# A change to a kernel

A Trainium2 kernel in Tile. Each change is traced through the code before it is run; then its result is given, and at the end why.

## The inputs

From the reference program:

~~~python
D_MODEL = 2048
BATCH = 1
SEQ = 512
DEPTH = 1
DEC_BATCH = 8
DEC_SEQ = 8
PAST_LEN = 1024
PAGE_SIZE = 128
N_RET_HEADS = 8
RET_DK = 128
RET_DV = 128
RET_CHUNK = 128
ROPE_BASE = 10000.0
N_DIFF_HEADS = 8
DIFF_D = 64
DIFF_DV = 2 * DIFF_D
Q_BLOCK = 128
N_BUCKETS = 32
MAX_EXACT = N_BUCKETS // 2
MAX_DISTANCE = 128
N_MEM = 256
N_XHEADS = 4
X_HEAD_DIM = 128
D_FF = -(-8 * D_MODEL // (3 * 256)) * 256
RMS_EPS = 1e-6
RET_W = N_RET_HEADS * RET_DV
DIFF_W = N_DIFF_HEADS * DIFF_DV
MIX_WIDTH = RET_W + DIFF_W
IN_COLS = (N_RET_HEADS * RET_DK, N_RET_HEADS * RET_DK, RET_W, RET_W,
           N_DIFF_HEADS * 2 * DIFF_D, N_DIFF_HEADS * 2 * DIFF_D, DIFF_W)
D_IN = sum(IN_COLS)
IN_SPLITS = tuple(int(v) for v in np.cumsum(IN_COLS)[:-1])
kernel_name = 'hymba_retention_diffattn_decoder_step'
~~~

The reference program's inputs, by name, type and shape:

~~~text
x_prompt: float32 [1, 512, 2048]
x_sample: float32 [8, 8, 2048]
cache_k: float32 [1, 80, 128, 8, 128]
cache_v: float32 [1, 80, 128, 8, 128]
state_ret: float32 [1, 8, 8, 128, 128]
cache_mem_k: float32 [1, 8, 256, 4, 128]
cache_mem_v: float32 [1, 8, 256, 4, 128]
page_table: int32 [8, 8]
mem_prompt: float32 [1, 256, 2048]
rel_bias: float32 [32, 8]
norm_pre_mix: float32 [1, 2048]
norm_post_mix: float32 [1, 2048]
norm_pre_x: float32 [1, 2048]
norm_post_x: float32 [1, 2048]
norm_pre_ffn: float32 [1, 2048]
norm_post_ffn: float32 [1, 2048]
norm_mem: float32 [1, 2048]
w_in: float32 [1, 2048, 7168]
w_out: float32 [1, 2048, 2048]
ret_gn: float32 [1, 1024]
diff_gn: float32 [1, 1024]
lam_q1: float32 [1, 64]
lam_k1: float32 [1, 64]
lam_q2: float32 [1, 64]
lam_k2: float32 [1, 64]
w_xq: float32 [1, 2048, 512]
w_xk: float32 [1, 2048, 512]
w_xv: float32 [1, 2048, 512]
w_xo: float32 [1, 512, 2048]
w_gate: float32 [1, 2048, 5632]
w_up: float32 [1, 2048, 5632]
w_down: float32 [1, 5632, 2048]
~~~

## The kernel

This version passes the check below. Parts that the changes do not touch are left out, as marked.

~~~python
import math
from contextlib import ExitStack
from types import SimpleNamespace
import numpy as np
import concourse.bacc as bacc
import concourse.bass as bass
import concourse.tile as tile
from concourse import mybir
from concourse._compat import with_exitstack
from concourse.bass_utils import run_bass_kernel_spmd
from concourse.masks import make_identity
F32 = mybir.dt.float32
# ... lines 13 to 18 left out
PSUM = bass.MemoryType.PSUM
DRAM = bass.MemoryType.DRAM
P = 128
D = 2048
KT = D // P
TP, NB, TS = 512, 8, 8
NS = NB * TS
T = TP + NS
# ... lines 27 to 41 left out
def step_kernel(ctx: ExitStack, tc: tile.TileContext, a: dict, o: dict):
    nc = tc.nc
    V, S, G, TE, SY = nc.vector, nc.scalar, nc.gpsimd, nc.tensor, nc.sync
    def act(out, in_, func, **kw):
        S.activation(out, in_, func, **kw)
    cp = ctx.enter_context(tc.tile_pool(name="cp", bufs=1))
    wp = ctx.enter_context(tc.tile_pool(name="wp", bufs=2))
    tg = ctx.enter_context(tc.tile_pool(name="tg", bufs=5))
    ap_ = ctx.enter_context(tc.tile_pool(name="acts", bufs=1))
    dp = ctx.enter_context(tc.tile_pool(name="dp", bufs=1, space=DRAM))
# ... lines 52 to 59 left out
    mixd = dp.tile([KT, P, T], F32, name="mixd")
    x1d = dp.tile([KT, P, T], F32, name="x1d")
    x2d = dp.tile([KT, P, T], F32, name="x2d")
    fd = dp.tile([FT, P, T], F32, name="fd")
# ... lines 64 to 69 left out
    def wraw(src, name, n=1024):
        raw = wp.tile([P, 1024], F32, tag="wraw", name=f"wr_{name}", bufs=3)
# ... lines 72 to 74 left out
        hi = wp.tile([P, 1024], F32R, tag="whi", name=f"wh_{name}")[:, :n]
# ... lines 76 to 92 left out
        whi, wlo = w
# ... lines 94 to 96 left out
    def dpair(name):
        t = pd.tile([P, 2, 512], F32, tag="d", name=name)
# ... lines 99 to 115 left out
    def gemm_group(src, xs, evacs, name, order, prep, prs=None, pre=None, raw=None):
# ... lines 117 to 119 left out
        for c in range(KT // 2):
# ... lines 121 to 124 left out
            for i in (2 * c, 2 * c + 1):
                k = order[i]
                for j in range(nb):
                    wi = 2 * j + i - 2 * c
                    mm3(prs[j][0], (ws[0][:, wi, :], ws[1][:, wi, :]), xs[k], i == 0, i == KT - 1)
# ... lines 130 to 142 left out
    def bcast_rstd(accs, out, n, width, tag, bk=None, dve=True):
        accs = accs if isinstance(accs, list) else [accs]
        bk = bk or bank
        cw = next(c for c in (128, 96, 64) if width % c == 0)
# ... lines 147 to 160 left out
        if dve:
            V.tensor_tensor(
                out[:cw].rearrange("p (c j) -> p c j", j=cw),
                ident[:cw, :cw].unsqueeze(1).to_broadcast([cw, nch, cw]),
                r[:cw, :nch].unsqueeze(2).to_broadcast([cw, nch, cw]),
# ... lines 166 to 183 left out
    def slot(i, name, dtype=F32):
        pool = ap_ if i < 32 else spool["s2"]
        return pool.tile([P, T], dtype, tag=SL[i], name=name)
    acts = [None] * KT
    def new_act(k, nm):
        hi, lo = slot(k, f"{nm}h{k}", F32R), slot(16 + k, f"{nm}l{k}", F32R)
        acts[k] = xhalves(hi, lo)
        return hi, lo
    NAT = list(range(KT))
    def opslot(op, st):
        return op * 8 + st
# ... lines 195 to 199 left out
    def strassen_env(fp, fbank):
        ops = [[None] * 8 for _ in range(7)]
        hx = [None] * KT
        xgs = [None] * KT
# ... lines 204 to 206 left out
        def mkpair(oh, ol, st, src, e0, e1):
            hi = slot(opslot(oh, st), f"oph{oh}_{st}", F32R)
            lo = slot(opslot(ol, st), f"opl{ol}_{st}", F32R)
# ... lines 210 to 213 left out
        def put_x(k, y, gain):
            st = k % 8
            xg = slot(opslot(OBH if k < 8 else OBL, st), f"xg{k}")
            act(xg, y, AF.Copy, scale=gain)
            xgs[k] = xg
            if k < 8:
                p0 = hl(slot(opslot(O11, st), f"op11_{st}", F32R))
# ... lines 221 to 249 left out
        def strassen(b0, b1, nm):
# ... lines 251 to 257 left out
                for st in range(8):
                    for i, (wx, xi) in enumerate(((0, 0), (0, 1), (1, 0))):
                        TE.matmul(
                            bk[:, :HN],
                            w[wx][:, st, :],
                            ops[op][st][xi],
                            start=first and st == 0 and i == 0,
                            stop=st == 7 and i == 2,
                            skip_group_check=True,
                        )
            def ctmp(name):
                return fp.tile([P, HN], F32, tag="ctmp", name=f"{name}{nm}", bufs=4)
            a11 = wraw(b0[0], f"a11{nm}")
            prod(X, wsplit3(a11, f"p1{nm}"), O11, True)
            p1 = ctmp("p1")
            act(p1, X[:, :HN], AF.Copy)
            yield None
            t0, t1 = t576(f"c0{nm}"), t576(f"c1{nm}")
            a21 = raw2(f"a21{nm}", b1[0])
            a22 = wraw(b1[1], f"a22{nm}")
            s1 = raw2(f"s1{nm}")
            V.tensor_tensor(s1, a21, a22, ALU.add)
            V.tensor_tensor(a21, a11, a21, ALU.subtract)
            V.tensor_tensor(a11, s1, a11, ALU.subtract)
            prod(Y, wsplit3(a11, f"p6{nm}"), OT2, True)
            u2 = ctmp("u2")
            V.tensor_tensor(u2, Y[:, :HN], p1, ALU.add)
            a12 = raw2(f"a12{nm}", b0[1])
            prod(X, wsplit3(a12, f"p2{nm}"), O21, False)
            act(t0[:, :HN], X[:, :HN], AF.Copy)
            V.tensor_tensor(a12, a12, a11, ALU.subtract)
            prod(Y, wsplit3(a21, f"p7{nm}"), OT3, False)
            u3 = ctmp("u3")
            V.tensor_tensor(u3, Y[:, :HN], p1, ALU.add)
            prod(Z, wsplit3(s1, f"p5{nm}"), OT1, True)
            V.tensor_tensor(t1[:, HN:], Z[:, :HN], u3, ALU.add)
            prod(Y, wsplit3(a22, f"p4{nm}"), OT4, False)
            V.tensor_tensor(t1[:, :HN], Y[:, :HN], p1, ALU.add)
            prod(Z, wsplit3(a12, f"p3{nm}"), O22, False)
            V.tensor_tensor(t0[:, HN:], Z[:, :HN], u2, ALU.add)
            yield t0, t1
        return SimpleNamespace(ops=ops, hx=hx, w2=w2, put_x=put_x, build_t=build_t, strassen=strassen)
    with ExitStack() as pha:
        cA = pha.enter_context(tc.tile_pool(name="cA", bufs=1))
        rstd = cA.tile([P, T], F32, name="rstd")
        qd = dp.tile([8, P, T], F32, name="qd")
# ... lines 304 to 310 stand in the diff
        pf1 = ph1.enter_context(tc.tile_pool(name="pf1", bufs=8, space=PSUM))
        def fb1(name):
            return pf1.tile([P, 512], F32, tag="f", name=name)
        e1 = strassen_env(fa, fb1)
        acc = fa.tile([P, T], F32, name="acc0")
        def prep_x(k):
            xk = t576(f"x{k}")
            SY.dma_start(xk, a["xT"][k])
            e1.put_x(k, xk, gains[:, GPM + k : GPM + k + 1])
            if k == 0:
                act(acc, xk, AF.Square)
            else:
                act(xk, xk, AF.Square)
                G.tensor_tensor(acc, acc, xk, ALU.add)
        inr = [t576(f"inr{j}") for j in range(4)]
        gemm_group(
            a["w_in_g"],
            e1.hx,
            [lambda _: None] * 4,
            "in",
            SO,
            prep_x,
            prs=[apair(f"in{j}", fb1) for j in range(4)],
            raw=inr,
        )
        for i in range(3):
            S.dma_start(rawd[i], inr[i])
        for st in range(8):
            e1.build_t(st)
        lamv = cA.tile([64, 4], F32, name="lamv")
        SY.dma_start(lamv, a["lam"])
        lamp = cA.tile([64, 2], F32, name="lamp")
        V.tensor_tensor(lamp, lamv[:, 0:2], lamv[:, 2:4], ALU.mult)
        lps = fb1("lps")
        TE.matmul(lps[:, :2], ones[:64], lamp, start=True, stop=True)
        lame = cA.tile([P, 2], F32, name="lame")
        act(lame, lps[:, :2], AF.Exp)
        ncoef = cA.tile([P, 2], F32, name="ncoef")
        G.memset(ncoef[:, 0:1], 1.0)
        V.tensor_tensor(ncoef[:, 1:2], lame[:, 1:2], lame[:, 0:1], ALU.subtract)
        V.tensor_scalar(ncoef[:, 1:2], ncoef[:, 1:2], -LAM_INIT, None, ALU.add)
        dgn = cA.tile([P, 8], F32, name="dgn")
        V.tensor_scalar(dgn, gains[:, GDIF : GDIF + 8], 1.0 - LAM_INIT, None, ALU.mult)
        pti = e1.w2("pti")[:, :64].bitcast(I32)
        SY.dma_start(pti, a["page_table"].to_broadcast([P, NB * NPG]))
        ptf = e1.w2("ptf")[:, :64]
        V.tensor_copy(ptf, pti)
        io = cA.tile([P, 1], I32, name="io")
        G.iota(io, pattern=[[0, 1]], base=0, channel_multiplier=1)
        iof = cA.tile([P, 1], F32, name="iof")
        V.tensor_copy(iof, io)
        idx = cA.tile([P, NB * NPG], U32, name="idx")
        V.tensor_scalar(idx, ptf, float(P), iof, ALU.mult, ALU.add)
        rb33 = cA.tile([33, 8], F32, name="rb33")
        SY.dma_start(rb33[:32], a["rel_bias"])
        G.memset(rb33[32:33, :], NEG)
        ohp = e1.w2("ohp")[:33, :BW]
        SY.dma_start(ohp, a["oh_p"])
        biasd = [dp.tile([P, BW], F32, name=f"biasd{h}") for h in range(8)]
        br8d = dp.tile([8, BW], F32, name="br8d")
        def prep_bias():
            row = e1.w2("brow")[:8, :BW]
            p0, p1 = fb1("bp0"), fb1("bp1")
            TE.matmul(p0[:8], rb33, ohp[:, :512], start=True, stop=True)
            TE.matmul(p1[:8, : BW - 512], rb33, ohp[:, 512:], start=True, stop=True)
            act(row[:, :512], p0[:8], AF.Copy)
            act(row[:, 512:], p1[:8, : BW - 512], AF.Copy)
            SY.dma_start(br8d, row)
            for h in range(8):
                SY.dma_start(biasd[h], br8d[h : h + 1, :].to_broadcast([P, BW]))
        rb4 = cA.tile([P, 8], F32, name="rb4")
        SY.dma_start(rb4, a["rel_bias4"])
        msel = cA.tile([P, 2, 16], F32, name="msel")
        SY.dma_start(msel, a["msel"])
        newm = cA.tile([P, 8], F32, name="newm")
        SY.dma_start(newm, a["newm"])
        selp = e1.w2("selp")[:, :128]
        SY.dma_start(selp, a["selp"])
# ... lines 389 to 395 stand in the diff
            act(t, t, AF.Silu)
            S.dma_start(gd[h], t)
        def fin_in(b, t):
            h = b % 8
            if b >= 48 or 40 <= b < 48:
                V.tensor_tensor(t, t, rstd, ALU.mult)
                S.dma_start(o["vT" if b >= 48 else "kT"][h], t)
            elif b >= 32:
                V.scalar_tensor_tensor(t, t, 0.125, rstd, ALU.mult, ALU.mult)
                S.dma_start(qd[h], t)
            elif b >= 24:
                gate_out(h, t)
            else:
                S.dma_start(rawd[RAW[b]], t)
        units = [(32 + h, 40 + h) for h in range(8)] + [(48 + 2 * i, 49 + 2 * i) for i in range(4)]
        units += [(25, 26), (27, 28), (4, 5), (6, 7)]
        for n, (b0, b1) in enumerate(units):
            steps = e1.strassen(a["w_in"][b0], a["w_in"][b1], f"in{n}")
            next(steps)
            if n == 0:
                bcast_rstd(acc, rstd, D, T, "rs0", fb1, dve=False)
                gate_out(0, inr[3])
            ts = next(steps)
            if n == 1:
                prep_bias()
            for b, t in zip((b0, b1), ts):
                fin_in(b, t)
        ph1.close()
        pda = pha.enter_context(tc.tile_pool(name="pda", bufs=3, space=PSUM))
        paa = pha.enter_context(tc.tile_pool(name="paa", bufs=3, space=PSUM))
        pua = pha.enter_context(tc.tile_pool(name="pua", bufs=1, space=PSUM))
        pra = pha.enter_context(tc.tile_pool(name="pra", bufs=1, space=PSUM))
        def bank_a(name):
            return paa.tile([P, 512], F32, tag="a", name=name)
        def rbank(name):
            return pra.tile([P, 512], F32, tag="r", name=name)
        def half_block(src, xs, evac, name, order=NAT):
            ps = [None, None]
            ws = []
            for c in range(2):
                ws = wload(src[order[8 * c] // 8], f"{name}_{c}")
                for h in range(2):
                    if c == 0:
                        ps[h] = pda.tile([P, 512], F32, tag="d", name=f"{name}_{h}")
                    for i in range(8):
# ... lines 441 to 444 left out
        tA = pha.enter_context(tc.tile_pool(name="tA", bufs=2))
        def t512(name):
            return tA.tile([P, 512], F32, tag="t512", name=name, bufs=6)
        def r512(name):
            return tA.tile([P, 512], F32, tag="r512", name=name, bufs=4)
        def rsmall(name, w=2):
            return tA.tile([P, 8], F32, tag="smallr", name=name, bufs=2)[:, :w]
        def small(name, w=2):
            return tA.tile([P, 8], F32, tag="small", name=name, bufs=8)[:, :w]
        def kvt(name, w=1024):
            return tA.tile([P, 1024], F32, tag="kv", name=name, bufs=4)[:, :w]
        for st in range(8):
            t = t576(f"xh{st}")
            SY.dma_start(t[:, :HN], a["xT"][st][:, HN:])
            p1 = hl(slot(opslot(OAH, st), f"xh{st}", F32R))
# ... lines 460 to 462 left out
        qts = tA.tile([P, 8, NS], F32, name="qts", bufs=1)
        kts = tA.tile([P, 8, NS], F32, name="kts", bufs=1)
        vts = tA.tile([NS, 8, P], F32, name="vts", bufs=1)
        msb = tA.tile([P, 8, NS], F32, name="msb", bufs=1)
# ... lines 467 to 469 left out
        def prep_samples():
# ... lines 471 to 473 left out
            for g in range(2):
                pvs = sbank(f"vns{g}")
                for hh in range(4):
                    h = 4 * g + hh
                    SY.dma_start(msb[:, h, :], o["vT"][h][:, TP:])
                    TE.transpose(pvs[:NS, hh * P : (hh + 1) * P], msb[:, h, :], ident)
                V.tensor_copy(vts[:, 4 * g : 4 * g + 4, :].rearrange("p h v -> p (h v)"), pvs[:NS])
# ... lines 481 to 485 left out
        def prep_sample_bias():
            near = tA.tile([P, 512], F32, name="near", bufs=1)
            wt = tA.tile([P, 120], F32, name="wt", bufs=1)
            G.memset(wt, NEG)
            p0, p1 = bank_a("sb0"), bank_a("sb1")
            for i in range(2):
                ohs = kvt(f"ohs{i}", 520)
                SY.dma_start(ohs, a["oh_s"][i])
                lt = tA.tile([P, 8, 16], F32, tag="lt", name=f"lt{i}", bufs=1)
                V.tensor_tensor(
                    lt,
                    rb4.unsqueeze(2).to_broadcast([P, 8, 16]),
                    msel[:, i : i + 1, :].to_broadcast([P, 8, 16]),
# ... lines 499 to 504 left out
            V.tensor_tensor(wt[:, 56:64], p1[:, :8], newm, ALU.add)
            return near, wt
        def norm_rows(on, src, ss):
            act(ss, ss, AF.Sqrt, scale=1.0 / P, bias=epst)
            V.reciprocal(ss, ss)
            V.tensor_tensor(
                on.rearrange("p (c v) -> p c v", c=4),
                src.rearrange("p (c v) -> p c v", c=4),
                ss.unsqueeze(2).to_broadcast([P, 4, P]),
                ALU.mult,
            )
        def to_cols(on, nm, bk=None):
# ... lines 517 to 520 left out
        def norm_store(on, ss, dst, gcol, nm):
# ... lines 522 to 525 left out
            S.dma_start(dst, om)
        def diff_prompt(h):
            q, k, v = (tA.tile([P, TP], F32, tag=f"p{c}", name=f"p{c}{h}", bufs=1) for c in "qkv")
# ... lines 529 to 540 left out
            for qb in range(4):
# ... lines 542 to 544 left out
                for m in range(2):
# ... lines 546 to 549 left out
                    V.tensor_tensor_reduce(
                        st[:, :nk], ps[:, :nk], tb[:, 512 - nk :], 1.0, -3e38, ALU.add, ALU.max, mx[:, m : m + 1]
# ... lines 552 to 561 left out
                V.scalar_tensor_tensor(
                    pr[0][:, :nk], pr[1][:, :nk], cf[:, 1:2], pr[0][:, :nk], ALU.mult, ALU.add
# ... lines 564 to 575 left out
                sq = tA.tile([P, P], F32, tag="ssq", name=f"sq{h}_{qb}", bufs=1)
# ... lines 577 to 584 left out
        def ssmall(name, w=2):
            return tA.tile([P, 8], F32, tag="smallu", name=name, bufs=8)[:, :w]
        def sample_unit(b):
            nm = f"u{b}"
            near, wt = sbias
            pr = tA.tile([P, PAST + NS], F32, tag="sp", name=f"p{nm}", bufs=1)
            mx = ssmall(f"mx{nm}", 3)
            qz = tA.tile([P, 4, 48], F32, tag="qz", name=f"qz{nm}", bufs=2)
# ... lines 593 to 599 left out
            for c in range(2):
# ... lines 601 to 614 left out
                bias = near[:, 0:1].to_broadcast([P, 512]) if c == 0 else near
                V.tensor_tensor_reduce(
                    pr[:, c * 512 : (c + 1) * 512], ps, bias, 1.0, -3e38, ALU.add, ALU.max, mx[:, c : c + 1]
                )
            ps = sbank(f"sn{nm}")
            for e in range(2):
                for hp in range(4):
                    h = 2 * hp + e
                    TE.matmul(
                        ps[32 * hp : 32 * hp + 32, :NS],
# ... lines 625 to 630 left out
            V.tensor_tensor_reduce(
                pr[:, PAST:],
                ps[:, :NS],
# ... lines 634 to 636 left out
                ALU.add,
# ... lines 638 to 640 left out
            nmx, sm, cs = ssmall(f"nm{nm}", 1), ssmall(f"sm{nm}", 1), tA.tile([P, 64], F32, tag="cs", name=f"cs{nm}", bufs=1)
# ... lines 642 to 649 left out
            TE.matmul(ptn[:NS, :64], pr[:, PAST:], cs, start=True, stop=True)
            at = tA.tile([P, 9 * 64 + 24], F32, tag="sat", name=f"at{nm}", bufs=1)
            G.memset(at[:, 512:], 0.0)
            V.tensor_copy(at[:, :512], pt)
            V.tensor_copy(at[:NS, 512:576], ptn[:NS, :64])
# ... lines 655 to 668 left out
            ov(8, at[:NS], vts.rearrange("p h v -> p (h v)"))
            sq = tA.tile([P, P], F32, tag="ssq2", name=f"sq{nm}", bufs=1)
# ... lines 671 to 675 left out
            ob = tA.tile([P, 2, P], F32, tag="ob", name=f"ob{nm}", bufs=1)
            V.tensor_tensor(
                ob,
                po[:, : 2 * P].rearrange("p (b v) -> p b v", b=2),
                rs.unsqueeze(2).to_broadcast([P, 2, P]),
# ... lines 681 to 685 left out
            for e in range(2):
                V.tensor_tensor(
                    msb[:, e::2, b * 8 : b * 8 + 8],
                    pt2[:, e * P : (e + 1) * P].rearrange("p (h t) -> p h t", h=4)[:, :, 8 * e : 8 * e + 8],
                    dgn[:, e::2].unsqueeze(2).to_broadcast([P, 4, 8]),
                    ALU.mult,
                )
            if b == NB - 1:
                for h in range(8):
                    S.dma_start(mixd[8 + h][:, TP:], msb[:, h, :])
        NGA = 5
        omd = dp.tile([7 - NGA, P, T], F32, name="omd")
        rot = [None, None]
        scz = tA.tile([NS, NB, 32], F32, name="scz", bufs=1)
        G.memset(scz, 0.0)
        def prep_ret():
            rt = tA.tile([P, 2 * T], F32, name="rot", bufs=1)
            rot[0], rot[1] = rt[:, :T], rt[:, T:]
            SY.dma_start(rot[0], a["rotc"])
            SY.dma_start(rot[1], a["rots"])
            V.tensor_tensor(rot[0], rot[0], rstd, ALU.mult)
            V.tensor_tensor(rot[1], rot[1], rstd, ALU.mult)
        def ev_rot(dst, nm):
            def f(parts):
                t1 = t576(f"rt_{nm}")
                for ps, vw in parts:
                    V.tensor_tensor(vw(dst), ps, vw(rot[0]), ALU.mult)
                    V.tensor_tensor(vw(t1)[0:64], ps[64:128], vw(rot[1])[64:128], ALU.mult)
                    V.tensor_tensor(vw(t1)[64:128], ps[0:64], vw(rot[1])[0:64], ALU.mult)
                G.tensor_tensor(dst, dst, t1, ALU.add)
            return f
        def ret_dense(h):
            q = tA.tile([P, T], F32, tag="q", name=f"rq{h}")
            k = tA.tile([P, T], F32, tag="k", name=f"rk{h}")
            v = tA.tile([P, T], F32, tag="v", name=f"rv{h}", bufs=1)
            def block(b, ev, nm):
                if b in RAW:
                    t = t576(f"l{nm}")
                    SY.dma_start(t, rawd[RAW[b]])
                    ev([(t, lambda x: x)])
                else:
                    half_block(a["w_in"][b], acts, ev, nm, NAT if b != 1 else NAT[8:] + NAT[:8])
            block(h, ev_rot(q, f"q{h}"), f"rq{h}")
            block(8 + h, ev_rot(k, f"k{h}"), f"rk{h}")
            block(16 + h, lambda parts: evac_mul(v, parts, rstd), f"rv{h}")
            return q, k, v
        def ret_head(h, q, k, v):
            gam = 1.0 - 2.0 ** (-5.0 - h)
            cd, g8 = gam**128, gam**8
            rc = tA.tile([P, 384], F32, tag="rc", name=f"rc{h}", bufs=1)
            SY.dma_start(rc, a["retc"][h])
            s0 = tA.tile([P, NB, P], F32, tag="s0", name=f"s0_{h}", bufs=1)
            SY.dma_start(s0, a["state"][h])
            pk, pv = rbank(f"rkn{h}"), rbank(f"rvn{h}")
            for i in range(4):
                TE.transpose(pk[:, i * P : (i + 1) * P], k[:, i * P : (i + 1) * P], ident)
                TE.transpose(pv[:, i * P : (i + 1) * P], v[:, i * P : (i + 1) * P], ident)
            kn, vn = r512(f"rkn{h}"), r512(f"rvn{h}")
            V.tensor_scalar(kn, pk, kdec[:, h : h + 1], None, ALU.mult)
            act(vn, pv, AF.Copy)
            pss = rbank(f"rsn{h}")
# ... lines 747 to 756 stand in the diff
                rc[:NS, 256:320].rearrange("p (b t) -> p b t", b=NB),
                ALU.mult,
            )
            pc = rbank(f"rsc{h}")
            for i in range(4):
                cs = slice(i * P, (i + 1) * P)
                TE.matmul(pc[:, cs], k[:, cs], q[:, cs], start=True, stop=True)
            sc = r512(f"rsc{h}")
            V.tensor_tensor(
                sc.rearrange("p (c j) -> p c j", c=4),
                pc.rearrange("p (c j) -> p c j", c=4),
                rc[:, 0:128].unsqueeze(1).to_broadcast([P, 4, P]),
                ALU.mult,
            )
            qd = t576(f"qd{h}")
            G.tensor_tensor(
                qd[:, :TP].rearrange("p (c j) -> p c j", c=4),
                q[:, :TP].rearrange("p (c j) -> p c j", c=4),
                rc[:, 128:256].unsqueeze(1).to_broadcast([P, 4, P]),
                ALU.mult,
            )
            G.tensor_tensor(qd[:, TP:], q[:, TP:], rc[:, 320:384], ALU.mult)
            pst = rbank(f"rst{h}")
            for i in range(4):
                cs = slice(i * P, (i + 1) * P)
                TE.matmul(pst[:, cs], kn[:, cs], vn[:, cs], start=True, stop=True)
            st = r512(f"rst{h}")
            V.tensor_copy(st[:, 0:P], pst[:, 0:P])
            for i in range(1, 4):
                V.scalar_tensor_tensor(
                    st[:, i * P : (i + 1) * P],
                    st[:, (i - 1) * P : i * P],
                    cd,
                    pst[:, i * P : (i + 1) * P],
                    ALU.mult,
                    ALU.add,
                )
            S.dma_start(o["retp"][h], st[:, 3 * P :])
            po = rbank(f"ro{h}")
            for i in range(4):
                cs = slice(i * P, (i + 1) * P)
                TE.matmul(po[:, cs], sc[:, cs], vn[:, cs], start=True, stop=i == 0)
                if i > 0:
                    TE.matmul(po[:, cs], qd[:, cs], st[:, (i - 1) * P : i * P], start=False, stop=True)
            ss = rsmall(f"rss{h}", 4)
            on = r512(f"ron{h}")
            for i in range(4):
                sq = tA.tile([P, P], F32, tag="ssqr", name=f"rsq{h}_{i}", bufs=1)
                act(sq, po[:, i * P : (i + 1) * P], AF.Square, accum_out=ss[:, i : i + 1])
            norm_rows(on, po, ss)
            gcol = gains[:, GRET + h : GRET + h + 1]
            pt = to_cols(on, f"r{h}", rbank)
            om = t576(f"rom{h}")
            act(om[:, :TP], pt, AF.Copy, scale=gcol)
            pos = rbank(f"ros{h}")
            for g in range(2):
                pg = pos[:, g * P : (g + 1) * P]
                TE.matmul(
                    pg,
                    scz[:, 4 * g : 4 * g + 4, :].rearrange("p b c -> p (b c)"),
                    vns,
                    start=True,
                    stop=False,
                    skip_group_check=True,
                )
                for j in range(4):
                    c0 = TP + 8 * (4 * g + j) - 24
                    TE.matmul(
                        pg[32 * j : 32 * j + 32],
                        qd[:, c0 : c0 + 32],
                        s0[:, 4 * g + j, :],
                        start=False,
                        stop=True,
                        skip_group_check=True,
                    )
            rs = rsmall(f"rs{h}", 2)
            for g in range(2):
                sq = tA.tile([P, P], F32, tag="ssqr", name=f"rsqs{h}_{g}", bufs=1)
                act(sq, pos[:, g * P : (g + 1) * P], AF.Square, accum_out=rs[:, g : g + 1])
            act(rs, rs, AF.Sqrt, scale=1.0 / P, bias=epst)
            V.reciprocal(rs, rs)
            ob = r512(f"rob{h}")[:, : 2 * P]
            V.tensor_tensor(
                ob.rearrange("p (g v) -> p g v", g=2),
                pos[:, : 2 * P].rearrange("p (g v) -> p g v", g=2),
                rs.unsqueeze(2).to_broadcast([P, 2, P]),
                ALU.mult,
            )
            pt2 = rbank(f"rot{h}")
            for g in range(2):
                TE.transpose(pt2[:, g * P : (g + 1) * P], ob[:, g * P : (g + 1) * P], ident)
            act(
                om[:, TP:].rearrange("p (b t) -> p b t", b=NB),
                pt2[:, : 2 * P].rearrange("p (b c) -> p b c", b=NB)[:, :, 24:32],
# ... lines 851 to 869 stand in the diff
            if h < NGA:
                SY.dma_start(gt, gd[h])
            else:
                def ev(parts):
                    evac_mul(gt, parts, rstd)
                    act(gt, gt, AF.Silu)
                half_block(a["w_in"][24 + h], acts, ev, f"rg{h}")
                if h < 7:
                    om = t576(f"rol{h}")
                    SY.dma_start(om, omd[h - NGA])
            V.tensor_tensor(gt, gt, om, ALU.mult)
            if h == 7:
                hi, lo = new_act(7, "mx")
                split(hi, lo, gt)
            else:
                S.dma_start(mixd[h], gt)
        prep_ret()
        for h in range(8):
            r = ret_dense(h)
            diff_prompt(h)
            if h == 0:
                prep_samples()
                sbias = prep_sample_bias()
            sample_unit(h)
            om = ret_head(h, *r)
            if h < NGA:
                ret_gate(h, om)
            elif h < 7:
                S.dma_start(omd[h - NGA], om)
        for h in range(NGA, 8):
            ret_gate(h, om)
    pctx = ctx.enter_context(ExitStack())
    pd = pctx.enter_context(tc.tile_pool(name="pd", bufs=2, space=PSUM))
    pa = pctx.enter_context(tc.tile_pool(name="pa", bufs=3, space=PSUM))
    pu_ = pctx.enter_context(tc.tile_pool(name="pu", bufs=1, space=PSUM))
    bctx = ctx.enter_context(ExitStack())
    m0 = ctx.enter_context(ExitStack())
    m0p = m0.enter_context(tc.tile_pool(name="m0", bufs=1))
    yctx = ExitStack()
    yp = yctx.enter_context(tc.tile_pool(name="yp", bufs=1))
    korder = list(range(8, 16)) + list(range(8))
    def prep_mix(k):
        if k == 7:
            return
        m = t576(f"mx{k}")
# ... lines 915 to 917 left out
    def post_evac(dst, acc, g0):
        def mk(j):
            def f(parts):
# ... lines 921 to 926 left out
                if j > 0:
                    (V if j == KT - 1 else G).tensor_tensor(acc, acc, sq, ALU.add)
            return f
        return mk
    acc1 = yp.tile([P, T], F32, name="acc1")
    acc2 = m0p.tile([P, T], F32, name="acc2")
    rsb = yp.tile([P, T], F32, name="rsb")
    xr = [yp.tile([P, T], F32, tag=f"xr{k}", name=f"xr{k}") for k in range(KT)]
    mk = post_evac(lambda j: xr[j], acc1, GQM)
# ... lines 936 to 940 left out
    def prep_mem():
        for k in range(KT):
# ... lines 943 to 949 left out
            else:
                act(mt[:, NMEM : 2 * NMEM], mt[:, :NMEM], AF.Square)
                G.tensor_tensor(macc, macc, mt[:, NMEM : 2 * NMEM], ALU.add)
    mkT, mvn = [], []
    def mem_block(j):
        po = pd.tile([P, 2, 512], F32, tag="d", name=f"mem{j}")[:, 0, :NMEM]
        for kh in range(2):
            ws = wload(a["w_mem"][j, kh], f"mem{j}_{kh}")
            for k8 in range(8):
                k = kh * 8 + k8
                mm3([(po, 0)], (ws[0][:, k8, :], ws[1][:, k8, :]), mact[k], k == 0, k == KT - 1)
        t = m0p.tile([P, NMEM], F32, tag=f"mk{j}" if j < 4 else "mvt", name=f"mkv{j}")
        V.tensor_tensor(t, po, mrs, ALU.mult)
        S.dma_start(o["memT"][j], t)
        if j < 4:
            mkT.append(t)
        else:
# ... lines 967 to 969 left out
            vn = m0p.tile([P, NMEM], F32, name=f"mvn{j}")
            act(vn, pv[:, :NMEM], AF.Copy)
            mvn.append(vn)
    for j in range(2, KT):
# ... lines 974 to 980 left out
    def add_dram(y, src, direct):
        if direct:
            t = t576("xk")
            SY.dma_start(t, src)
            V.tensor_tensor(y, y, t, ALU.add)
        else:
            G.dma_start(y, src, accum_op=ALU.add)
    def prep_b1(k):
        ym = xr[k]
        y = t576(f"ym{k}")
        V.tensor_tensor(y, ym, rsb, ALU.mult)
        add_dram(y, a["xT"][k], k < 2)
        hi, lo = new_act(k, "h2")
        split(hi, lo, y, gains[:, GPX + k : GPX + k + 1])
        S.dma_start(x1d[k], y)
        if k == 0:
            act(acc2, y, AF.Square)
        else:
            act(ym, y, AF.Square)
            G.tensor_tensor(acc2, acc2, ym, ALU.add)
    rsx = m0p.tile([P, T], F32, name="rsx")
    xqs = m0p.tile([P, XH, NS + 24], F32, name="xqs")
    G.memset(xqs[:, :, NS:], 0.0)
    xq = [None] * XH
    u0 = pu_.tile([P, 512], F32, tag="u", name="xq_u")
    a0 = bank("xq_3a")
    xprs = [dpair("xq_0"), dpair("xq_1"), apair("xq_2")]
    xprs.append(
        (
            [(a0[:, :HN], 0), (u0[:, :HN], 1)],
            [(a0[:, :HN], lambda t: t[:, :HN]), (u0[:, :HN], lambda t: t[:, HN:T])],
        )
    )
    for h in range(XH):
        xq[h] = t576(f"xq{h}")
    def ev_xq_raw(h):
        def f(_):
            V.tensor_tensor(xq[h], xq[h], rsx, ALU.mult)
            V.tensor_copy(xqs[:, h, :NS], xq[h][:, TP:])
        return f
    gemm_group(
        a["w_xq_g"],
        acts,
        [ev_xq_raw(h) for h in range(XH)],
        "xq",
        NAT,
        prep_b1,
        prs=xprs,
# ... lines 1029 to 1046 stand in the diff
        lo = slot(opslot(h, 5), f"ol{h}", F32R)
        oact.append((hi, lo))
        oxs.append(xhalves(hi, lo))
    xos = m0p.tile([P, XH, NS], F32, name="xos")
    SC = 128.0**-0.5
    def small2(name, w):
        return m0p.tile([P, 8], F32, tag="sm2", name=name, bufs=8)[:, :w]
    def softmax_rows(ps, pr, n, nm):
        nmx, sm = small2(f"m{nm}", n), small2(f"z{nm}", n)
        V.tensor_reduce(nmx, ps, AX.X, ALU.max, negate=True)
        V.tensor_scalar(nmx, nmx, SC, None, ALU.mult)
        for j in range(n):
            act(pr[j], ps[:, j, :], AF.Exp, scale=SC, bias=nmx[:, j : j + 1], accum_out=sm[:, j : j + 1])
        V.reciprocal(sm, sm)
        return sm
    def cross_sample(b0):
        nm = f"s{b0}"
        kcs, vcs = [], []
        for j in range(2):
            kk, vv = [], []
            for i in range(2):
                t = cl(f"xkc{b0 + j}_{i}")
                SY.dma_start(t, a["cmk"][b0 + j, i])
                kk.append(t)
            for i in range(2):
                t = cl(f"xvc{b0 + j}_{i}")
                SY.dma_start(t, a["cmv"][b0 + j, i])
                vv.append(t)
            kcs.append(kk)
            vcs.append(vv)
        ps = pu_.tile([P, 512], F32, tag="u", name=f"xss{b0}")
        for j in range(2):
            for hh in range(XH):
                TE.matmul(
                    ps[32 * hh : 32 * hh + 32, j * NMEM : (j + 1) * NMEM],
                    xqs[:, hh, 8 * (b0 + j) : 8 * (b0 + j) + 32],
                    kcs[j][hh // 2][:, (hh % 2) * NMEM : (hh % 2 + 1) * NMEM],
                    start=True,
                    stop=True,
                )
        psv = ps.rearrange("p (j k) -> p j k", j=2)
        pr = ct(f"yp{b0}")
        sm = softmax_rows(psv, [pr[:, j * NMEM : (j + 1) * NMEM] for j in range(2)], 2, nm)
        prv = pr.rearrange("p (j k) -> p j k", j=2)
        V.tensor_tensor(prv, prv, sm.unsqueeze(2).to_broadcast([P, 2, NMEM]), ALU.mult)
        pt = bank(f"yt{b0}")
        for i in range(4):
            TE.transpose(pt[:, i * P : (i + 1) * P], pr[:, i * P : (i + 1) * P], ident)
        ptb = ct(f"ypt{b0}")
# ... lines 1096 to 1104 left out
                        vcs[j][i][:, hh * P : (hh + 1) * P],
                        start=i == 0,
                        stop=i == 1,
                    )
        ob = ct(f"yob{b0}")[:, : 2 * P]
        V.tensor_copy(ob, po[:, : 2 * P])
        pt2 = bank(f"yt2{b0}")
        for j in range(2):
            TE.transpose(pt2[:, j * P : (j + 1) * P], ob[:, j * P : (j + 1) * P], ident)
        V.tensor_copy(
            xos[:, :, 8 * b0 : 8 * b0 + 16].rearrange("p h (j t) -> p j h t", j=2),
            pt2[:, : 2 * P].rearrange("p (j h t) -> p j h t", j=2, h=XH)[:, :, :, 0:8],
        )
    def cross_prompt(h):
        ps = pd.tile([P, 2, 512], F32, tag="d", name=f"xs{h}")
        for qb in range(4):
            TE.matmul(
                ps[:, qb // 2, (qb % 2) * NMEM : (qb % 2 + 1) * NMEM],
                xq[h][:, qb * P : (qb + 1) * P],
                mkT[h],
                start=True,
                stop=True,
            )
        psv = ps.rearrange("p a (b k) -> p (a b) k", b=2)
        prs = [ct(f"xp{h}_{i}") for i in range(2)]
        sm = softmax_rows(psv, [prs[j // 2][:, (j % 2) * NMEM : (j % 2 + 1) * NMEM] for j in range(4)], 4, f"p{h}")
        pt = [bank(f"xt{h}_{k}") for k in range(2)]
        for i in range(2):
            prv = prs[i].rearrange("p (j k) -> p j k", j=2)
            V.tensor_tensor(
                prv, prv, sm[:, 2 * i : 2 * i + 2].unsqueeze(2).to_broadcast([P, 2, NMEM]), ALU.mult
            )
            for j in range(2):
                for k in range(2):
                    qb = 2 * i + j
                    TE.transpose(
                        pt[k][:, qb * P : (qb + 1) * P], prs[i][:, j * NMEM + k * P : j * NMEM + (k + 1) * P], ident
                    )
        pts = [ct(f"xpt{h}_{k}") for k in range(2)]
        act(pts[0], pt[0], AF.Copy)
        V.tensor_copy(pts[1], pt[1])
        po = bank(f"xo{h}")
        for k in range(2):
            TE.matmul(po, mvn[h][:, k * P : (k + 1) * P], pts[k], start=k == 0, stop=k == 1)
        split(oact[h][0][:, :TP], oact[h][1][:, :TP], po)
# ... lines 1150 to 1164 stand in the diff
        split(oact[h][0][:, TP:], oact[h][1][:, TP:], xos[:, h, :])
    yctx.close()
    m0.close()
    spool["s2"] = ctx.enter_context(tc.tile_pool(name="s2", bufs=1))
    fp = ctx.enter_context(tc.tile_pool(name="fp", bufs=1))
    acc3 = fp.tile([P, T], F32, name="acc3")
    acc4 = fp.tile([P, T], F32, name="acc4")
    rsf = fp.tile([P, T], F32, name="rsf")
    def w2(name):
        return fp.tile([P, 1024], F32, tag="wraw2", name=name, bufs=3)
    yslot = {}
    free = [opslot(op, 7) for op in range(7)] + [opslot(op, 6) for op in range(7)]
    for st in range(6, -1, -1):
        for k in (st, st + 8):
            yslot[k] = free.pop(0)
    yx = [None] * KT
    def ydst(j):
        yx[j] = slot(yslot[j], f"yx{j}") if j in yslot else w2(f"yx{j}")[:, :T]
        return yx[j]
    mk = post_evac(ydst, acc3, GQX)
    for j in range(KT):
        outs, parts = dpair(f"xo_{j}")
        if j % 2 == 0:
            ws = wload(a["w_xo"][j // 2], f"xo{j}")
        for k in range(XH):
            i = (j % 2) * 4 + k
            mm3(outs, (ws[0][:, i, :], ws[1][:, i, :]), oxs[k], k == 0, k == XH - 1)
        mk(j)(parts)
    pctx.close()
    pf = ctx.enter_context(tc.tile_pool(name="pf", bufs=8, space=PSUM))
    def fbank(name):
        return pf.tile([P, 512], F32, tag="f", name=name)
    bcast_rstd(acc3, rsf, D, T, "rsb2", fbank)
    e2 = strassen_env(fp, fbank)
    def prep_b2(k):
        ym = yx[k]
        y = t576(f"ym2_{k}")
        V.tensor_tensor(y, ym, rsf, ALU.mult)
        add_dram(y, x1d[k], k in (0, 8))
        e2.put_x(k, y, gains[:, GPF + k : GPF + k + 1])
        S.dma_start(x2d[k], y)
        if k == 0:
            act(acc4, y, AF.Square)
        else:
            act(ym, y, AF.Square)
            G.tensor_tensor(acc4, acc4, ym, ALU.add)
# ... lines 1211 to 1218 left out
    def ev_up(i):
        def f(_):
# ... lines 1221 to 1223 left out
            S.dma_start(fd[i], u)
# ... lines 1225 to 1235 left out
    for st in range(8):
        e2.build_t(st)
    for p in range(1, FT // 2):
        b0, b1 = 2 * p, 2 * p + 1
        steps = e2.strassen(a["w_gate"][b0], a["w_gate"][b1], f"g{p}")
        next(steps)
# ... lines 1242 to 1245 left out
        gs = next(steps)
# ... lines 1247 to 1250 left out
        next(steps)
        us = next(steps)
        for i in range(2):
            V.tensor_tensor(us[i], us[i], rsf, ALU.mult)
            V.tensor_tensor(us[i], us[i], gs[i], ALU.mult)
            S.dma_start(fd[b0 + i], us[i])
    ORD = [O11, OAH, OAL, OBH, OBL, O2H, O2L]
    sfree = [opslot(op, st) for op in ORD for st in range(8)]
# ... lines 1259 to 1262 left out
    def load_f(c, n):
        fs = []
        for i in range(n):
            t = t576(f"f{c}_{i}")
            SY.dma_start(t, fd[c * 8 + i])
            hi = slot(fsl[c % 2][2 * i], f"fh{c}_{i}", F32R)
            lo = slot(fsl[c % 2][2 * i + 1], f"fl{c}_{i}", F32R)
# ... lines 1270 to 1272 left out
    ys = [None] * KT
    x2 = []
    for c in range(NFC):
        fs = [xhalves(*f) for f in load_f(c, 8)]
        for j in range(KT):
            if c == NFC - 1 and j >= 2 and j % 2 == 0:
                for k in range(j - 2, KT if j == 14 else j):
                    t = slot(sfree[24 + k], f"x2_{k}")
# ... lines 1281 to 1286 left out
            if c == 0:
                ys[j] = slot(ysl[j], f"ys{j}")
            for ps, vw in parts:
                if c == 0:
                    act(vw(ys[j]), ps, AF.Copy)
                else:
                    V.tensor_tensor(vw(ys[j]), vw(ys[j]), ps, ALU.add)
# ... lines 1294 to 1299 left out
    held = iter(sfree[:16])
    def w2r(name):
        return fp.tile([P, 1024], F32R, tag="wraw2", name=name, bufs=3)
    def last_w(l):
        raw = wraw(a["w_down_l"][l], f"dl{l}")
        r = "p (k c) -> p k c"
        if l in (4, 5, 6):
            out = []
            for jj in range(2):
                hi = slot(next(held), f"wh_dl{l}_{jj}", F32R)[:, :512]
                lo = slot(next(held), f"wl_dl{l}_{jj}", F32R)[:, :512]
# ... lines 1311 to 1321 left out
            hi = wp.tile([P, 1024], F32R, tag="whi", name=f"wh_dl{l}")
# ... lines 1323 to 1326 left out
        for jj in range(2):
            js = slice(jj * 512, (jj + 1) * 512)
            lj = slot(next(held), f"wl_dl{l}_{jj}", F32R)[:, :512] if lo is None else lo[:, js]
# ... lines 1330 to 1335 left out
    def final_norm(h):
# ... lines 1337 to 1339 left out
        for k in range(KT):
            y = ys[k][:, hs]
            V.scalar_tensor_tensor(y, y, gains[:, GQF + k : GQF + k + 1], rsy[:, hs], ALU.mult, ALU.mult)
            (V if k % 4 == 3 else G).tensor_tensor(y, y, x2[k][:, hs], ALU.add)
            (SY if k % 2 else S).dma_start(o["yT"][k][:, hs], y)
    wl = []
    for h in range(2):
        hs = cols[h]
        n = hs.stop - hs.start
        for j in range(KT):
# ... lines 1350 to 1357 left out
            V.tensor_tensor(ys[j][:, hs], ys[j][:, hs], pb[:, :n], ALU.add)
# ... lines 1359 to 1361 left out
            else:
                sq = t576(f"ysq{h}_{j}")[:, :n]
                act(sq, ys[j][:, hs], AF.Square)
                (V if j % 2 == 0 or j > 11 else G).tensor_tensor(ac[:, hs], ac[:, hs], sq, ALU.add)
    final_norm(1)
def _consts():
# ... lines 1368 to 1370 left out
    pos = np.concatenate([np.arange(TP)] + [PAST + np.arange(TS)] * NB).astype(f4)
# ... lines 1372 to 1386 left out
        same = (j // 8)[None, :] == (j // 8)[:, None]
# ... lines 1388 to 1393 left out
    c["bdm"] = (np.arange(64)[:, None] // 8 == np.arange(8)[None, :]).astype(f4)
# ... lines 1395 to 1430 left out
def _wgroup(ws, order):
    w = np.stack([v.reshape(KT, P, P)[order] for v in ws])
    nb = len(ws)
    return np.ascontiguousarray(
        w.reshape(nb, KT // 2, 2, P, P).transpose(1, 3, 0, 2, 4).reshape(KT // 2, P, nb * 2, P)
    )
def kernel(**inp):
# ... lines 1438 to 1440 left out
    x = np.concatenate([n["x_prompt"][0], n["x_sample"].reshape(NS, D)], 0)
    A["xT"] = np.ascontiguousarray(x.T.reshape(KT, P, T))
    A["memT"] = np.ascontiguousarray(n["mem_prompt"][0].T.reshape(KT, P, NMEM))
    cols = []
    for nm in ("norm_pre_mix", "norm_post_mix", "norm_pre_x", "norm_post_x", "norm_pre_ffn", "norm_post_ffn", "norm_mem"):
        cols.append(n[nm][0].reshape(KT, P).T)
# ... lines 1447 to 1450 left out
    A["page_table"] = np.ascontiguousarray(n["page_table"].reshape(1, NB * NPG))
# ... lines 1452 to 1458 left out
    nat = list(range(KT))
# ... lines 1460 to 1476 left out
    wd = n["w_down"][0].reshape(FT, P, KT, P)
    A["w_down"] = np.ascontiguousarray(
        wd[: 8 * NFC].reshape(NFC, 8, P, KT, P).transpose(0, 3, 2, 1, 4)
# ... lines 1480 to 1485 left out
    A["state"] = np.ascontiguousarray(n["state_ret"][0][:, :, perm, :].transpose(1, 2, 0, 3))
    A["cmk"] = np.ascontiguousarray(
        n["cache_mem_k"][0].reshape(NB, NMEM, 2, 2, P).transpose(0, 2, 4, 3, 1).reshape(NB, 2, P, 512)
    )
    A["cmv"] = np.ascontiguousarray(n["cache_mem_v"][0].reshape(NB, 2, P, XH * P))
    A.update(_consts())
    outs = {
        "yT": (KT, P, T),
# ... lines 1494 to 1496 left out
        "rets": (8, P, NB, P),
# ... lines 1498 to 1511 left out
    rs = R["rets"][:, inv].transpose(2, 0, 1, 3)
    mt = R["memT"].transpose(2, 0, 1)
    ac = np.ascontiguousarray
    return (
        ac(y[:TP])[None],
        ac(y[TP:]).reshape(NB, TS, D),
# ... lines 1518 to 1522 left out
        ac(kt[TP:]).reshape(1, NB, TS, 8, P),
        ac(vt[TP:]).reshape(1, NB, TS, 8, P),
        ac(rs)[None],
    )
~~~

## The check

Each version is built for the chip and then run in the instruction-level simulator with its race detector on. The run must end, and the outputs must be finite and agree with the reference within bounds. A version can fail by a data race, a semaphore race, a deadlock, NaN or inf, wrong values, a read of memory that it has not written, or a refusal by the build. The simulator fills memory that was never written with NaN and refuses most reads of bytes that still belong to an earlier tile. Tile gives a tile its slot at its first write; tiles of one tag take their slots in the order in which the code first writes them, while other ready work may be reordered; a deadlock over slots is found when the kernel is built.

## Change 1, to the kernel above

~~~diff
--- before.py
+++ after.py
@@ -304,7 +304,7 @@
         gd = dp.tile([8, P, T], F32, name="gd")
         rawd = dp.tile([7, P, T], F32, name="rawd")
         kdec = cA.tile([P, 16], F32, name="kdec")
-        bdm = cA.tile([NS, NB], F32, name="bdm")
+        kvd = dp.tile([NS, 8, 2 * P], F32, name="kvd")
         ph1 = pha.enter_context(ExitStack())
         spool["s2"] = ph1.enter_context(tc.tile_pool(name="s2a", bufs=1))
         fa = ph1.enter_context(tc.tile_pool(name="fa", bufs=1))
@@ -389,7 +389,6 @@
         selc = cA.tile([P, 64], F32, name="selc")
         V.scalar_tensor_tensor(selc, selp[:, 64:128], ncoef[:, 1:2], selp[:, 0:64], ALU.mult, ALU.add)
         SY.dma_start(kdec, a["kdec"])
-        SY.dma_start(bdm, a["bdm"])
         RAW = {0: 0, 8: 1, 16: 2, 4: 3, 5: 4, 6: 5, 7: 6}
         def gate_out(h, t):
             V.tensor_tensor(t, t, rstd, ALU.mult)
@@ -747,10 +746,11 @@
             TE.transpose(pss[:NS, 0:P], k[:, TP:], ident)
             TE.transpose(pss[:NS, P : 2 * P], v[:, TP:], ident)
             TE.matmul(pss[:NS, 256:320], k[:, TP:], q[:, TP:], start=True, stop=True)
-            kns = tA.tile([NS, P], F32, tag="kns", name=f"kns{h}", bufs=1)
-            vns = tA.tile([NS, P], F32, tag="vns", name=f"vns{h}", bufs=1)
+            kvs = tA.tile([NS, 2 * P], F32, tag="kvs", name=f"kvs{h}", bufs=2)
+            kns, vns = kvs[:, :P], kvs[:, P:]
             V.tensor_scalar(kns, pss[:NS, 0:P], kdec[:NS, 8 + h : 9 + h], None, ALU.mult)
             V.tensor_copy(vns, pss[:NS, P : 2 * P])
+            S.dma_start(kvd[:, h, :], kvs)
             V.tensor_tensor(
                 scz[:, :, 24:32],
                 pss[:NS, 256:320].rearrange("p (b t) -> p b t", b=NB),
@@ -851,19 +851,6 @@
                 AF.Copy,
                 scale=gcol,
             )
-            for i in range(2):
-                vbd = tA.tile([NS, 4, P], F32, tag="vbd", name=f"vbd{h}_{i}", bufs=1)
-                V.tensor_tensor(
-                    vbd,
-                    vns.unsqueeze(1).to_broadcast([NS, 4, P]),
-                    bdm[:, 4 * i : 4 * i + 4].unsqueeze(2).to_broadcast([NS, 4, P]),
-                    ALU.mult,
-                )
-                pu = rbank(f"ru{h}_{i}")
-                TE.matmul(pu, kns, vbd, start=True, stop=True)
-                s0v = s0[:, 4 * i : 4 * i + 4, :].rearrange("p b v -> p (b v)")
-                V.scalar_tensor_tensor(s0v, s0v, g8, pu, ALU.mult, ALU.add)
-            S.dma_start(o["rets"][h], s0)
             return om
         def ret_gate(h, om):
             gt = t576(f"rg{h}")
@@ -1029,18 +1016,44 @@
         pre=lambda: bcast_rstd(acc2, rsx, D, T, "rsx"),
         raw=xq,
     )
-    ctl = [opslot(op, st) for st in (0, 1, 2, 3, 6, 7) for op in range(4)]
-    cti = [0, 0]
+    ctl = [opslot(op, st) for st in (1, 2, 3, 6) for op in range(4)]
+    rul = [opslot(op, 7) for op in range(4)]
+    cti = [0, 0, 0]
     def cl(name):
-        i = cti[0]
+        i = cti[0] % KT
         cti[0] += 1
-        if i < KT:
-            return yp.tile([P, T], F32, tag=f"xr{i}", name=name)[:, :512]
-        return slot(ctl[i % len(ctl)], name)[:, :512]
+        return yp.tile([P, T], F32, tag=f"xr{i}", name=name)[:, :512]
     def ct(name):
-        i = ctl[(cti[1] + 16) % len(ctl)]
+        i = ctl[cti[1] % len(ctl)]
         cti[1] += 1
         return slot(i, name)[:, :512]
+    def rt(name):
+        i = rul[cti[2] % len(rul)]
+        cti[2] += 1
+        return slot(i, name)[:, :512]
+    kvs = [slot(opslot(op, 0), f"kvs{op}")[:NS, :512].rearrange("p (h c) -> p h c", h=2) for op in range(4)]
+    for op in range(4):
+        SY.dma_start(kvs[op], kvd[:, 2 * op : 2 * op + 2, :])
+    bdm = m0p.tile([NS, NB], F32, name="bdm")
+    SY.dma_start(bdm, a["bdm"])
+    def state_update(i, sl, pu):
+        h, c = i // 2, i % 2
+        s0, vbd = sl(f"s0_{i}"), sl(f"vbd{i}")[:NS]
+        SY.dma_start(s0, a["state"][h][:, 4 * c : 4 * c + 4, :].rearrange("p b v -> p (b v)"))
+        V.tensor_tensor(
+            vbd.rearrange("p (b v) -> p b v", b=4),
+            kvs[h // 2][:, h % 2 : h % 2 + 1, P:].to_broadcast([NS, 4, P]),
+            bdm[:, 4 * c : 4 * c + 4].unsqueeze(2).to_broadcast([NS, 4, P]),
+            ALU.mult,
+        )
+        TE.matmul(pu, kvs[h // 2][:, h % 2, :P], vbd, start=True, stop=True)
+        V.scalar_tensor_tensor(s0, s0, (1.0 - 2.0 ** (-5.0 - h)) ** 8, pu, ALU.mult, ALU.add)
+        S.dma_start(o["rets"][h][:, 4 * c : 4 * c + 4, :].rearrange("p b v -> p (b v)"), s0)
+    sui = iter(range(16))
+    def fill(n):
+        for _ in range(n):
+            i = next(sui)
+            state_update(i, rt, pd.tile([P, 2, 512], F32, tag="d", name=f"ru{i}")[:, 0, :])
     oact, oxs = [], []
     for h in range(XH):
         hi = slot(opslot(h, 4), f"oh{h}", F32R)
@@ -1150,15 +1163,19 @@
     cross_sample(0)
     cross_sample(2)
     mem_block(4)
+    fill(4)
     mem_block(5)
     cross_prompt(0)
     cross_sample(4)
+    fill(4)
     cross_prompt(1)
     cross_sample(6)
     mem_block(6)
     cross_prompt(2)
     mem_block(7)
+    fill(4)
     cross_prompt(3)
+    fill(4)
     dsq = m0p.tile([P, 1], F32, name="dsq")
     act(dsq, epst, AF.Sqrt)
     for h in range(XH):
~~~

### Trace

1. The diff, hunk by hunk.
   - Hunk 1: `bdm` leaves pool `cA`; a DRAM tile `kvd` [64, 8, 256] appears in `dp`.
   - Hunk 2: the early load of `bdm` goes.
   - Hunk 3: tags `kns` and `vns` become one tag `kvs` [64, 256], bufs=2, with halves as views; a DMA on the ACT queue stores it to `kvd[:, h, :]`.
   - Hunk 4: the state update and the `o["rets"]` store leave `ret_head`; tag `vbd` goes from `tA`, as do two `rbank` uses per head.
   - Hunk 5: `cl` cycles over `xr0..15`; `ct` over 16 slots; new `rt` over 4 slots; `kvs` list in 4 slots; `bdm` in `m0p`; `state_update` and `fill`.
   - Hunk 6: four `fill(4)` calls between the cross-attention steps, on PSUM tag `d`.

2. Can `kns` and `vns` as views lose a write? `V.tensor_scalar(kns, ...)` writes columns 0..127 of `kvs`, `V.tensor_copy(vns, ...)` columns 128..255, both on 64 partitions. `S.dma_start(kvd[:, h, :], kvs)` then reads all 256. The other reader is the matmul of `scz` with `vns`, rhs [64, 128]. All read bytes have a writer. For head 2 the slot of head 0 is reused, and Tile's release covers both the DMA and that matmul. Space in `tA`: old tags 512 + 512 + 2048 bytes, new 2 × 1024; it shrinks by 1024 bytes.

3. What did the removed block order? It read `s0` and wrote it in place, after the `pos` matmuls. Now `s0` (tag `s0`, bufs=1) is only loaded and read by `s0[:, 4 * g + j, :]`; its next load for head h+1 waits for those reads. `rbank` has one buffer and every tile is consumed in code order. `g8` is left unused, and `kns` remains needed through the DMA.

4. `kvd` to the new `kvs` list. For op 0 the load reads `kvd[:, 0:2, :]`, shape [64, 2, 256]; for op 3, `kvd[:, 6:8, :]`. The destination is `[:NS, :512]` viewed as [64, 2, 256]. Shapes agree. Two queues, ACT for the stores and SP for the loads, give no order of themselves: the Trainium skill's DMA page says a dependent DMA must wait on the first one's completion semaphore. `kvd` is a Tile tile, so its read-after-write is tracked and that wait is generated. All eight heads store before, since the loop over `range(8)` runs `ret_head` each time.

5. Slot collisions. `opslot(op, st)` is op*8+st. Sets for op 0..3: `kvs` st 0 → 0, 8, 16, 24; `ctl` st 1, 2, 3, 6; `oact` st 4 and 5; `rul` st 7 → 7, 15, 23, 31. They are disjoint and total 32. The old `ctl` used st 0,1,2,3,6,7, so the passing version already took all of these after the `h2` operands. Those operands (slots k and 16+k) are last read in the `xq` group, whose code precedes the first write of `kvs[0]`. The four `kvs` tiles keep their slots until the last `fill`, and nothing else asks for those tags until after `m0.close()`.

6. Does `cl` at 16 buffers starve? It is called 8 times per `cross_sample`, 32 in all. Trips: `cross_sample(0)` takes xr0..7, `(2)` xr8..15, `(4)` xr0..7 again, `(6)` xr8..15. Reuse of xr0 waits for the score matmul of `cross_sample(0)`, which needs only earlier tiles. The shape is [P, T] as for the original `xr` tiles, whose last readers sit in `prep_b1`. `yp` is still open, as `yctx.close()` comes after the last call.

7. Does `ct` at 16 slots starve? The printed calls are 3 per `cross_sample` and 4 per `cross_prompt`, with every tile consumed inside its own function. The live set is at most 4 in code order; a wrap meets only tiles with all readers earlier. Some lines of `cross_sample` are left out, but 16 slots leave wide room for the visible pattern.

8. `rt` in `fill`. Update 0: `s0` in 7, `vbd` in 15; update 1: 23 and 31; update 2: 7 and 15 again; update 15: 23 and 31. Could update 2 wait in a circle? Its load into 7 waits for the ACT-queue store of update 0, which waits for its Vector add, matmul and `vbd`; none depends on anything later. `next(sui)` is called 4 × 4 = 16 times on `range(16)`, exactly used up.

9. PSUM tag `d`, bufs=2. `pd.tile(...)[:, 0, :]` is [128, 512] fp32 = 2048 bytes, one bank. `mem_block` and `cross_prompt` consume their `d` tiles inside themselves, so no tile is held across a `fill`. A reuse of the tag waits for the `scalar_tensor_tensor` that reads `pu`. Bank sharing between different live tiles cannot arise, for each live tile has its own banks.

10. The operands of update i=5: h=2, c=1. `a["state"][2][:, 4:8, :]` as "p b v -> p (b v)" is [128, 512] from the host layout (8, P, NB, P). `kvs[1][:, 0:1, 128:]` is [64, 1, 128] broadcast to [64, 4, 128]; `bdm[:, 4:8]` broadcast likewise; `vbd` [64, 512] is wholly written. The matmul has lhsT `kvs[1][:, 0, :128]` [64, 128] and rhs [64, 512]. One group with start=True and stop=True overwrites its bank. The Vector add has one PSUM input, `pu`, within the Trainium skill's PSUM limit of one per VectorE instruction. Both SBUF inputs of the mask product start at partition 0.

11. Values. The factor `(1.0 - 2.0 ** (-5.0 - h)) ** 8` equals the old `gam**8`. Column blocks 4c..4c+3 match the old `4 * i`. The stores cover h 0..7, c 0..1 once each. The source is the unmodified input state, as before.

12. Names. `rt` in `prep_ret` and `kvs` in `ret_head` are locals of those functions, so the outer `rt` and `kvs` do not disturb them. `bdm` is loaded from `a["bdm"]`, still in `_consts`, before its first read. It adds 32 bytes per partition to `m0p`; that pool's total cannot be formed from the printed lines.

13. Later users of slots 7, 15, 23, 31 are the `yx` tiles through `yslot`; their first writes wait for release of the last `s0` and `vbd`, so the `rets` stores complete first.

14. Weighing: no fault was found. The riskiest new access is the DRAM round trip through `kvd`, closed by `kvd = dp.tile(...)`, which puts both ends under Tile's tracking. Next is slot sharing, closed by the disjoint st sets. The version is expected to pass; the remainder lies in unprinted lines and the pool total of `m0`.

Verdict before the run: it passes the check (chance of passing: 90 in 100).

### Result

The version passed the check.

## Why change 1 passed

A near version deadlocked:

~~~text
DeadlockException: Deadlock detected!
Tile mkv7_14634 (needed by I-14635, InstTensorTensor from kernel.py::949) is waiting for a slot of tag 'mvt' of pool 'm0' (bufs=1); all of that tag's slots are held by mkv6_14528.
Tile s0_14_14728 (needed by I-14730, InstDMACopy from kernel.py::1039) is waiting for a slot of tag 'ac3' of pool 'acts' (bufs=1); all of that tag's slots are held by xp2_0_14541.
Tile ypt6_14442 (needed by I-14443, InstActivation from kernel.py::46) is waiting for a slot of tag 'ac18' of pool 'acts' (bufs=1); all of that tag's slots are held by xvc6_0_14407.
[cut]
~~~

From that version to this one:

~~~diff
--- before.py
+++ after.py
@@ -1017,15 +1017,18 @@
         raw=xq,
     )
-    ctl = [opslot(op, st) for st in (1, 2, 3, 6, 7) for op in range(4)]
-    cti = [0, 0]
+    ctl = [opslot(op, st) for st in (1, 2, 3, 6) for op in range(4)]
+    rul = [opslot(op, 7) for op in range(4)]
+    cti = [0, 0, 0]
     def cl(name):
-        i = cti[0]
+        i = cti[0] % KT
         cti[0] += 1
-        if i < KT:
-            return yp.tile([P, T], F32, tag=f"xr{i}", name=name)[:, :512]
-        return slot(ctl[i % len(ctl)], name)[:, :512]
+        return yp.tile([P, T], F32, tag=f"xr{i}", name=name)[:, :512]
     def ct(name):
-        i = ctl[(cti[1] + 12) % len(ctl)]
+        i = ctl[cti[1] % len(ctl)]
         cti[1] += 1
+        return slot(i, name)[:, :512]
+    def rt(name):
+        i = rul[cti[2] % len(rul)]
+        cti[2] += 1
         return slot(i, name)[:, :512]
     kvs = [slot(opslot(op, 0), f"kvs{op}")[:NS, :512].rearrange("p (h c) -> p h c", h=2) for op in range(4)]
@@ -1051,5 +1054,5 @@
         for _ in range(n):
             i = next(sui)
-            state_update(i, ct, pd.tile([P, 2, 512], F32, tag="d", name=f"ru{i}")[:, 0, :])
+            state_update(i, rt, pd.tile([P, 2, 512], F32, tag="d", name=f"ru{i}")[:, 0, :])
     oact, oxs = [], []
     for h in range(XH):
~~~

The easy place to break was slot sharing between cache loads, cross-attention scratch and state-update scratch. In the near version `cl` spilled past 16 into the 20 slots of `ctl`, which `ct` also used, and each `fill(4)` took eight `ct` calls. Counting calls from 0, call 26 of `cl` is `xvc6_0`: 26 % 20 = 6, slot 18. Call 34 of `ct` is `ypt6`: (34 + 12) % 20 = 6, slot 18 again. The value matmul that frees `xvc6_0` stands after `ypt6` in `cross_sample(6)`; its other operand is in left-out lines, likely `ptb`, the `ypt6` tile. So each waits on the other, which is the message's `ac18` line. Its `ac3` line (`s0_14`, `xp2_0`) lands on index 8 by the same count; it and the `mvt` line are likely followers.

Here `cl` returns only `xr` tiles through `i = cti[0] % KT`, and `state_update(i, rt, ...)` counts separately over `rul`. The rule, inferred from the message: a tile may not need a slot whose holder's last reader itself waits for that tile.

The kernel before change 1 also shared `ctl`, but with 24 slots and no fills: `cross_sample(6)` put its loads at indices 0 to 7 and its scratch at 9 to 11.

On a chip. No chip run of this version is shown, and a pass in the simulator leaves that open.

The trace in hindsight. The forecast was right. Steps 5 and 6 decided it: disjoint slot sets, and `xr` reuse that waits only on earlier readers. Step 3 is false in "every tile is consumed in code order": the first transpose into `pv` stands before three of `pk`'s transposes and its reader, with `bufs=1`; only reordering of ready work lets it through, as in the kernel before the change. Step 5 is false in "The four `kvs` tiles keep their slots until the last `fill`": each `fill(4)` reads one, `kvs[0]` in updates 0 to 3, so only `kvs[3]` lasts to the final one. Step 7 leaned on left-out lines of `cross_sample`; the near message fits three `ct` calls there. The pass settles the unformed `m0` total for the build.

To carry over. When new calls are added to a round-robin slot counter that longer-lived tiles also draw on, recount every index modulo the slot count and check that no tile lands on a slot whose holder is read only after it by work that itself waits for that tile.
